# A change to a kernel

A Trainium2 kernel in raw Bass. Each change is traced through the code before it is run; then its result is given, and at the end why.

## The inputs

From the reference program:

~~~python
D_MODEL = 1024
BATCH = 1
SEQ = 512
DEPTH = 1
HEAD_DIM = 64
RWKV_HEADS = 8
RWKV_DIM = RWKV_HEADS * HEAD_DIM
LORA_W = 64
LORA_A = 64
LORA_G = 128
RWKV_COLS = 3 * RWKV_DIM + LORA_W + LORA_A + LORA_G
ATTN_PATTERNS = ((128, 1), (512, 4), (2048, 16))
ATTN_HEADS_PER_GROUP = 4
ATTN_HEADS = ATTN_HEADS_PER_GROUP * len(ATTN_PATTERNS)
ATTN_DIM = ATTN_HEADS * HEAD_DIM
ATTN_COLS = 3 * ATTN_DIM
ATTN_OUT_DIM = ATTN_HEADS_PER_GROUP * HEAD_DIM
ROT_DIM = HEAD_DIM // 4
ROPE_THETA = 500000.0
N_BRANCH = 2
IN_COLS = RWKV_COLS + ATTN_COLS + N_BRANCH * D_MODEL
MOE_GROUPS = 4
EXPERTS_PER_GROUP = 8
N_EXPERTS = MOE_GROUPS * EXPERTS_PER_GROUP
TOP_K_INNER = 2
D_EXPERT = D_MODEL // 2
MOE_BLOCK = 128
NORM_EPS = 1e-6
GN_EPS = 64e-5
DEPTH_2 = 2
CHUNK = 64
N_HEADS_A = 8
N_IDX_HEADS = 8
D_IDX = 64
TOPK_MAX = 256
Q_BLOCK = 128
N_HEADS_B = 8
N_PAST_CHUNKS = 8
BAND = (N_PAST_CHUNKS + 1) * CHUNK
REL_LO = -(CHUNK - 1)
REL_HI = 256
N_REL = REL_HI - REL_LO + 1
EPS = 1e-6
def setup_inputs(seed=0):
    out = dict(first_inputs(seed))
    for name, value in second_inputs(seed + 1).items():
        if name != "x":
            out[name + "_2"] = value
    return out
def setup_inputs(seed=0):
    import zlib
    import numpy as np
    out = dict(_drawn_inputs(seed))
    spreads = {}
    factors = {'gn_w': 2.832,
     'q_norm_g': 8.0,
     'k_norm_g': 8.0,
     'b_merge': 4.344,
     'b_router_group': 4.395,
     'b_router_expert': 3.527,
     'g_mix_2': 8.0,
     'b_in_2': 7.071,
     'qn_a_2': 8.0,
     'kn_a_2': 8.0,
     'qn_b_2': 8.0,
     'kn_b_2': 8.0,
     'rel_bias_2': 8.0,
     'g_ffn_2': 6.74}
    for name, (base, spread) in spreads.items():
        noise = np.random.default_rng([zlib.crc32(name.encode()), seed]).standard_normal(out[name].shape)
        drawn = base * np.exp(spread * noise) if base else spread * noise
        out[name] = jnp.asarray(drawn.astype(out[name].dtype))
    for name, factor in factors.items():
        out[name] = (out[name] * factor).astype(out[name].dtype)
    return out
~~~

## The kernel

This version passes the check below. Parts that the changes do not touch are left out, as marked.

~~~python
import itertools
from contextlib import ExitStack
import numpy as np
import concourse.bass as bass
from concourse import mybir
F32 = mybir.dt.float32
I32 = mybir.dt.int32
F32R = mybir.dt.float32r
BF16 = mybir.dt.bfloat16
ALU = mybir.AluOpType
ACT = mybir.ActivationFunctionType
AX = mybir.AxisListType.X
M, AD, SU, MX = ALU.mult, ALU.add, ALU.subtract, ALU.max
COPY, EXP, SIG, SQRT, SQUARE, IDENT = ACT.Copy, ACT.Exp, ACT.Sigmoid, ACT.Sqrt, ACT.Square, ACT.Identity
NEG = -1e30
SENT = -3e38
SLOTS = 64
EPS = 1e-6
# ... lines 19 to 37 left out
def constants():
# ... lines 39 to 60 left out
    half = np.arange(8, dtype=np.float32)
# ... lines 62 to 76 left out
    def up(self, name, *label, by=1):
        self.counts[name] = self.counts.get(name, 0) + by
        if label:
            self.also(name, *label)
        return self.handle(name), by
# ... lines 82 to 86 left out
    def at(self, *label):
        if not self.known:
            return None, 0
        name, value = self.known[label]
        return self.handle(name), value
    def now(self, name):
        return self.handle(name), self.counts.get(name, 0)
# ... lines 94 to 104 left out
class Engine:
    def __init__(self, e):
        self.e, self.seen = e, {}
    def wait_ge(self, sem, value):
        if value > 0 and self.seen.get(id(sem), 0) < value:
            self.seen[id(sem)] = value
            self.e.wait_ge(sem, value)
    def branch(self, flag):
        return self.e.If(self.e.value_load(flag, min_val=0, max_val=1024) > 0)
    def matmul(self, *a, **k):
        return self.e.matmul(*a, **k)
    def transpose(self, *a, **k):
        return self.e.transpose(*a, **k)
    def activation(self, *a, **k):
        return self.e.activation(*a, **k)
    def tensor_tensor(self, *a, **k):
        return self.e.tensor_tensor(*a, **k)
    def tensor_scalar(self, *a, **k):
        return self.e.tensor_scalar(*a, **k)
    def scalar_tensor_tensor(self, *a, **k):
        return self.e.scalar_tensor_tensor(*a, **k)
# ... lines 126 to 131 left out
    def tensor_copy(self, *a, **k):
        return self.e.tensor_copy(*a, **k)
    def reciprocal(self, *a, **k):
        return self.e.reciprocal(*a, **k)
    def memset(self, *a, **k):
        return self.e.memset(*a, **k)
# ... lines 138 to 153 left out
def repeat_cols(a, w):
    return a.unsqueeze(2).to_broadcast([a.shape[0], a.shape[1], w])
# ... lines 156 to 160 left out
AT_CON, AT_COLB, AT_SMALL, AT_X, AT_H, AT_RING, AT_HALF, AT_FREE, TOP = (0, 1808, 2096, 2816, 6912, 15104, 19200, 25344,
                                                                       53200)
SIDE_BANKS = (4, 5, 6, 7)
GEMM_BANKS = (0, 1, 2, 3)
def program(nc, T, out):
    ctx = ExitStack()
    marks = Marks(nc, ctx)
    up, landed, also, at, now = marks.up, marks.landed, marks.also, marks.at, marks.now
    psum = ctx.enter_context(nc.psum_tensor("psum", [128, 8, 512], F32))
    def bank(i):
        return psum[:, i, :]
# ... lines 172 to 192 left out
    n_ss, n_rs, eps, n_one = small("n_ss", 4), small("n_rs", 4), small("eps", 1), small("n_one", 1)
    n_s0 = small("n_s0", 4)
# ... lines 195 to 200 left out
    X = sb("X", AT_X, 4, 1024)
# ... lines 202 to 208 left out
    def col(name, i, n=1):
        return colb[:, COLS[name][0] + i:COLS[name][0] + i + n]
    ident, ist = K("ident"), K("ist")
# ... lines 212 to 327 left out
    mbuf = {"m1": (glog, sb("m1mF", AT_FREE + 16384 + 8192, 4, 512))}
    W_AT = (AT_FREE + 8192, AT_FREE + 12288, AT_FREE, AT_FREE + 4096, AT_RING, AT_HALF, AT_H + 4096, AT_H)
    wslot = [sb(f"wslot{i}", lo, 4096) for i, lo in enumerate(W_AT)]
    EX_AT = AT_FREE + 16384
    hT = sb("hT", AT_H, 8, 512)
    xn2 = sb("xn2", EX_AT, 4, 1024)
# ... lines 334 to 340 stand in the diff
    e1, o1, o2, t32, inv = ex("e1", 4, 32), ex("o1", 4, 32), ex("o2", 4, 32), ex("t32", 4, 32), ex("inv", 4, 4)
    p1, p2, fl, stok, gslot = ex("p1", 4), ex("p2", 4), ex("fl", 1), ex("stok", 16), ex("gslot", 16)
    ohs, rank, under = ex("ohs", 4, 32), ex("rank", 4, 32), ex("under", 4, 32)
    share, shared = ex("share", 3, 128, dt=BF16), ex("shared", 16, 2)
    ohs16, sums16, tok16 = ex("ohs16", 4, 32, dt=BF16), ex("sums16", 2, 128, dt=BF16), ex("tok16", 8, dt=BF16)
    lgT = sb("lgT", AT_HALF + 5120, 512)
    XT = [sb("XT0", AT_HALF + 5120, 8, 128), sb("XT1", EX_AT + 4096, 8, 128)]
    gg, aa = ([ex(f"{n}0", 512), sb(f"{n}1", EX_AT + 5120 + 512 * i, 512)] for i, n in enumerate(("gg", "aa")))
    aT = [sb(f"aT{u}", AT_HALF + 4096 + 512 * u, 4, 128) for u in range(2)]
    Gt = [sb(f"Gt{u}", EX_AT + 1024 * u, 1024) for u in range(2)]
    YH, YL = [sb(f"Y{n}", EX_AT + 2048 + 1024 * i, 1024, dt=F32R) for i, n in enumerate("HL")]
    SelT, row512 = sb("SelT", EX_AT + 7168, 512, dt=F32R), sb("row512", EX_AT + 7680, 8, 64)
    xnc = sb("xnc", EX_AT + 4096, 4, 1024)
# ... lines 354 to 361 left out
    n2 = col("norm2p", 0, 8)
# ... lines 363 to 525 left out
        after = {(0, 0): [],
                 (0, 1): [("U", 0), ("shift", 12), ("shift", 13)],
                 (1, 0): [("x",)],
                 (1, 1): [("tables",), ("lora", 0, 0, 0)],
                 (1, 2): [("lora", 0, 0, 1), ("early", 0, 0, "cum")],
                 (1, 3): [("U", 1), ("lora", 0, 1, 0), ("shift", 4), ("kk", 0, "squares")],
# ... lines 532 to 613 left out
    def head_steps(ci):
        norm = [("square", 0), ("square", 1), ("rsqrt",), ("scale", 0), ("scale", 1)]
# ... lines 616 to 628 left out
        for tb in range(1, 4):
# ... lines 630 to 668 left out
    def tensor_program(pe):
        free = {b: [] for b in range(8)}
        def clear(b):
            for label in free[b]:
                pe.wait_ge(*at(*label))
# ... lines 674 to 741 left out
        def norm(tag, xn):
            taken = "L" if tag == "n1" else "ht"
            for b in SIDE_BANKS:
                clear(b)
            for t in range(4):
                pe.wait_ge(*at(tag, "xn", t))
                for k in range(4):
                    i = pe.transpose(bank(SIDE_BANKS[k])[:, t * 128:(t + 1) * 128], xn[:, t, k * 128:(k + 1) * 128], ident)
                    if t == 3:
                        i.then_inc(*up("norm_pe", tag, "turn", k))
                        free[SIDE_BANKS[k]] = [(tag, taken, k)]
            to_turn.extend((tag, taken, xn, k, SIDE_BANKS) for k in range(4, 8))
# ... lines 754 to 775 left out
        def turn_up_to(last, n=4):
            while to_turn and n and to_turn[0][3] <= last:
                tag, taken, xn, k, banks = to_turn.pop(0)
                b = banks[k - 4]
                clear(b)
                for t in range(4):
                    i = pe.transpose(bank(b)[:, t * 128:(t + 1) * 128], xn[:, t, k * 128:(k + 1) * 128], ident)
                i.then_inc(*up("norm_pe", tag, "turn", k))
                free[b] = [(tag, taken, k)]
                n -= 1
        def turn(tag, Z, j, b, ready, outs):
# ... lines 787 to 1065 left out
        def a1_permute(hp, b):
            clear(b)
            pe.wait_ge(*at("a1", "J", hp))
            for r in range(4):
                i = pe.transpose(bank(b)[:, r * 128:r * 128 + 128], J1[hp][:, r:512:4], ident)
            i.then_inc(*up("at_pe", "a1", "permute", hp))
            free[b] = [("a1", "was", hp)]
        def a1_spread(hp, what, b):
            clear(b)
            pe.wait_ge(*at("a1", "factors", hp))
            for r in range(4):
                for h in range(2):
                    i = pe.matmul(bank(b)[HP[h], r:512:4], {"FA": fA1, "FB": fB1}[what][:, hp, r, h:h + 1].to_broadcast([128, 64]),
                                  ident, start=True, stop=True)
            i.then_inc(*up("at_pe", "a1", "spread", what, hp))
            free[b] = [("a1", what, hp)]
        def merge(tag, Xa, Xb, ready_a, ready_b):
            plan, wo = merges[tag]
            for n, (half, _, br, prod) in enumerate(plan):
                run(gemm(tag, ("p", n), prod, (GEMM_BANKS, SIDE_BANKS)[n % 2], "weights", (Xa, Xb)[br],
                         (ready_a, ready_b)[br]))
# ... lines 1087 to 1103 stand in the diff
                i = pe.matmul(bank(2)[:, 36 * tb:36 * tb + 36], lgT[:, tb * 128:(tb + 1) * 128], ist[:, 0:36], start=True,
                              stop=True)
            i.then_inc(*up("moe_pe", "turned_logits"))
            clear(3)
            for n in range(10):
                pe.matmul(bank(3)[:, 0:128], ident, ident, start=True, stop=True)
            pe.wait_ge(*at("lg"))
            pe.wait_ge(*at("ohs16"))
            for tb in range(4):
                for t in range(tb + 1):
                    i = pe.matmul(bank(1)[:, tb * 32:tb * 32 + 32], sums16[:, 0, :] if t == tb else sums16[:, 1, :],
                                  ohs16[:, t, :], start=t == 0, stop=t == tb)
            i.then_inc(*up("moe_pe", "ranks"))
            for b, label in enumerate(("lgT", "rank", "lg", "lg")):
                free[b] = [(label, 0) if b == 0 else (label,)]
            first_in()
            slots(0)
        def first_in():
            pe.wait_ge(*at("Sel32"))
            pe.wait_ge(*at("xnc", 4))
            for half in range(2):
# ... lines 1125 to 1131 left out
                i.then_inc(*up("moe_pe", "xt", 0, half))
                free[b] = [("XT", 0, half)]
        def slots(part):
# ... lines 1135 to 1141 left out
            i.then_inc(*up("moe_pe", "slots", part))
            free[3] = [("stok", part)]
        def slot_shares():
# ... lines 1145 to 1151 left out
            i.then_inc(*up("moe_pe", "slot_shares"))
            free[7] = [("shared",)]
        def expert_in(j):
            u = j % 2
            pe.wait_ge(*at("gathered", j))
            for half in range(2):
# ... lines 1158 to 1162 left out
                i.then_inc(*up("moe_pe", "xt", j, half))
                free[b] = [("XT", j, half)]
        def scatter(j, x):
# ... lines 1166 to 1172 left out
            i.then_inc(*up("moe_pe", "scattered", j, x))
# ... lines 1174 to 1263 left out
        def projection(L):
            tag, n_side = f"p{L}", 0
            ready = {"ki": "twice", "ka": "twice", "qi": "rope", "qa": "rope", "qb": "scale", "kb": "scale"}
            for step, *args in projection_order(L):
# ... lines 1268 to 1273 left out
                if step == "turn":
# ... lines 1275 to 1277 left out
                    Z = Zk if who in ("ki", "ka") else HEADS[who][0]
# ... lines 1279 to 1293 left out
        def ffn(L):
            tag = f"f{L}"
            for part, (ups, nk, down) in enumerate(G_ffn[L]):
                for n, (c0, w, (gate, upw)) in enumerate(ups):
                    run(gemm(tag, ("g", part, n), gate, SIDE_BANKS, "weights", x_of, lambda k: (f"n4{L}", "L", k)))
                    run(gemm(tag, ("u", part, n), upw, GEMM_BANKS, "weights", x_of))
                for n, ch in enumerate(down):
                    run(gemm(tag, ("d", part, n), ch, (SIDE_BANKS, GEMM_BANKS)[n], "tokens",
                             lambda k: (aH[:, k, :], aL[:, k, :]), lambda k, part=part: (tag, "aL", part, k)))
        pe.wait_ge(*at("consts"))
        norm("n1", n1_xn)
        handlers = {"rkv": rkv_tile, "kk": rw_kk, "lora": rw_lora, "values": rw_values, "prep": rw_prep, "bonus": rw_bonus,
                    "loop": rw_loop, "gated": rw_gated, "turned": rw_turned, "gemm": rw_gemm,
                    "turn": a1_turn, "mods": lambda: modulation(0)}
# ... lines 1308 to 1311 left out
            pe.wait_ge(*at("qk_in", who))
        handlers |= {"score": a1_score, "turn1": a1_turn1, "out1": a1_out, "joint": a1_joint, "permute": a1_permute,
                     "spread": a1_spread}
        for step, *args in attention1_order():
            if step in handlers:
# ... lines 1317 to 1323 stand in the diff
            if j == 0:
                slots(1)
                slot_shares()
            if j == 1:
                pe.wait_ge(*at("fl"))
                clear(7)
                pe.matmul(bank(7)[:, 0:1], K("ones"), fl, start=True, stop=True).then_inc(*up("moe_pe", "flagged"))
# ... lines 1331 to 1338 left out
        for L in range(2):
# ... lines 1340 to 1357 left out
            raw_norm(f"n4{L}", GEMM_BANKS, SIDE_BANKS[2:4], lambda t, L=L: (f"m2_{L}", "x", 0, t))
            ffn(L)
    def scalar_program(ac):
        done = [0]
        def split_to(n, last=LAST_WOVEN):
            while done[0] <= min(n, last):
# ... lines 1364 to 1366 left out
                    ac.wait_ge(*at("tile", half_before[m]))
                ac.activation(tile_view(halfH[half_of[m]], m), tile_view(ring[ring_of[m]], m),
                              COPY).then_inc(*up("split_act", "hsplit", m))
                done[0] += 1
        def ahead(ch, last=LAST_WOVEN):
# ... lines 1372 to 1383 stand in the diff
            for t in range(4):
                ac.wait_ge(*at(*ready(t)))
                ac.activation(xn[:, t, :], X[:, t, :], SQUARE, scale=1.0 / 32,
                              accum_out=n_ss[:, t:t + 1]).then_inc(*up("norm_act", tag, "sq", t))
                if t >= 2:
                    lo, hi = (0, 3) if t == 2 else (3, 4)
                    ac.wait_ge(*now("norm_act"))
                    ac.activation(n_rs[:, lo:hi], n_ss[:, lo:hi], SQRT,
                                  bias=eps).then_inc(*up("norm_act", tag, "root", lo))
# ... lines 1393 to 1410 stand in the diff
                    ac.wait_ge(*at(tag, "turn", k))
                    i = ac.activation(hH[:, k, :], bank(SIDE_BANKS[k % 4]), COPY, scale=scale(k))
                else:
                    ac.wait_ge(*at(tag, "ht", k))
                    i = ac.activation(hH[:, k, :], ht[:, k % 2, :], COPY)
# ... lines 1416 to 1421 stand in the diff
            for half, ready, o in ((0, first, n_s0), (1, second, n_ss)):
                for t in range(4):
                    ac.wait_ge(*at(*ready(t)))
                    cs_ = slice(512 * half, 512 * half + 512)
                    ac.activation(xn[:, t, cs_], X[:, t, cs_], SQUARE, scale=1.0 / 32,
                                  accum_out=o[:, t:t + 1]).then_inc(*up("norm_act", tag, "sq", half, t))
            ac.wait_ge(*at(tag, "sum", 0))
            ac.activation(n_rs[:, 0:3], n_ss[:, 0:3], SQRT).then_inc(*up("norm_act", tag, "root", 0))
            ac.wait_ge(*at(tag, "sq", 1, 3))
            ac.activation(n_rs[:, 3:4], n_ss[:, 3:4], SQRT, bias=n_s0[:, 3:4]).then_inc(*up("norm_act", tag, "root", 3))
            for n, ts in enumerate((slice(0, 384), slice(384, 512))):
                ac.wait_ge(*at(tag, "spread", n))
                ac.activation(xn[:, 0, ts], bank(spare[n])[:, ts], COPY).then_inc(*up("norm_act", tag, "RS", n))
            split_to(first_tile, last)
            for k in range(8):
                ac.wait_ge(*at(tag, "ht", k))
                ac.activation(hH[:, k, :], ht[:, k % 2, :], IDENT, bias=shift(k)).then_inc(*up("norm_act", tag, "H", k))
# ... lines 1439 to 1444 left out
        def rw_kk(pr, x):
            if x == "root":
                ac.wait_ge(*at("kk_sum", pr))
                ac.activation(kk_n.rearrange("p t h -> p (t h)"), bank(Y_BANK)[:, 0:8], SQRT).then_inc(*up("rw_act", "kk_sqrt", pr))
        def rw_lora(pr, d, n):
            name = ("lw", "a")[n]
            ac.wait_ge(*at("pe", pr, d, name))
            ac.activation(SL[d][name], bank(ADA_BANK), SIG,
                          bias=col(("wd0", "ag0")[n], 4 * d + pr)).then_inc(*up(f"rw_act{d}", "ev", pr, d, name))
        def rw_values(pr):
# ... lines 1455 to 1459 left out
            ac.activation(Vn[pr % 2], bank(ADA_BANK), COPY).then_inc(*up("rw_act", "Vn", pr))
        def rw_early(pr, d, x):
            A, s = f"rw_act{d}", SL[d]
            if x == "cum":
                ac.wait_ge(*at("ev", pr, d, "cum"))
                ac.activation(s["e1"], s["cum"], EXP, scale=-DECAY).then_inc(*up(A, "ev", pr, d, "e1"))
                ac.activation(s["e3"], s["cum"], EXP, scale=DECAY).then_inc(*up(A, "ev", pr, d, "e3"))
            if x == "cl":
                ac.wait_ge(*at("ev", pr, d, "cl"))
                ac.activation(s["lw"], s["lw"], EXP, scale=-DECAY).then_inc(*up(A, "ev", pr, d, "elw"))
        def rw_prep(pr, d, i):
            if 5 <= i < 8:
# ... lines 1472 to 1474 left out
                ac.activation(piece(d, name), bank(CHAIN_BANKS[d][i % 2]),
                              COPY).then_inc(*up(f"rw_act{d}", "ev", pr, d, name))
            elif i >= 14 and PRODS[i - 14][0] in BY_ACT:
                name = PRODS[i - 14][0]
                ac.wait_ge(*at("pe", pr, d, name))
                ac.activation(piece(d, name), bank(CHAIN_BANKS[d][i % 2]),
                              COPY).then_inc(*up(f"rw_act{d}", "ev", pr, d, name))
        def rw_norming(pr, i):
            if i == 4:
                ac.wait_ge(*at("var_ms", pr))
                ac.activation(var, var, SQRT).then_inc(*up("rw_act", "var_root", pr))
        def rw_turned(pr):
            ac.wait_ge(*at("y_turned", pr))
            ac.activation(yH[pr], bank(CHAIN_BANKS[1][1]), COPY).then_inc(*up("rw_act", "yH", pr))
# ... lines 1489 to 1541 left out
        def root(tag, who, ss):
# ... lines 1543 to 1553 left out
        def attention(A):
            for t in range(A.n + A.lag + 5):
                yield t
                if t < A.n and A.last(t):
# ... lines 1558 to 1561 left out
                    for h in range(2):
                        S = A.S[:, n % A.n_s, h, 0:A.width[n]]
                        ac.activation(S, S, EXP, bias=A.nm[:, n % A.n_s, h:h + 1],
                                      accum_out=A.l[:, n % 8, h:h + 1]).then_inc(*up("at_act", A.tag, "e", n, h))
# ... lines 1566 to 1606 left out
        def experts():
# ... lines 1608 to 1611 left out
            for j in range(16):
# ... lines 1613 to 1622 left out
                for n in range(2):
# ... lines 1624 to 1626 left out
                    ac.activation(YH[:, n * 512:(n + 1) * 512], bank(2 + n), COPY,
                                  scale=gslot[:, j:j + 1]).then_inc(*up("moe_act", "YH", j, n))
# ... lines 1629 to 1688 left out
        def ffn(L):
            tag = f"f{L}"
            for part, (ups, nk, down) in enumerate(G_ffn[L]):
                for n, (c0, w, (gate, upw)) in enumerate(ups):
# ... lines 1693 to 1703 left out
                    for cb in range(nb):
# ... lines 1705 to 1707 left out
                        ac.activation(aH[:, d0 + cb, :], gs[:, cb, :],
                                      COPY).then_inc(*up("ev_act", tag, "aH", part, d0 + cb))
                for ch in down:
                    ahead(ch, LAST)
        for t in (1, 3):
            ac.dma_start(X[:, t, :], T["x"][0, t * 128:(t + 1) * 128, :]).then_inc(*landed(f"x{t}", "x_in", t))
        norm("n1", n1_xn, None, lambda k: col("norm1", k), lambda t: ("x_in", t), 0, LAST_WOVEN)
        ac.wait_ge(*at("consts"))
        ac.activation(cact, col("c", 0, 8), SIG).then_inc(*up("ev_act", "c_sig"))
        def rkv_tile(ci, ti):
            split_to(G_rkv[ci].tiles[ti][0] + 2)
        def rkv_out(ci):
            for cb in range(G_rkv[ci].w // 128):
                j = G_rkv[ci].c0 // 128 + cb
                ac.wait_ge(*at("rkv", ci, cb))
                ac.activation(U[:, j, 1:513], bank(GEMM_BANKS[cb]), COPY).then_inc(*up("ev_act", "U", j))
# ... lines 1724 to 1736 left out
        def a1_exp(u):
            ac.wait_ge(*at("a1", "nm", u))
            for h in range(2):
                ac.activation(S1[:, u % NS1, h, :], S1[:, u % NS1, h, :], EXP, bias=nm1[:, u, h:h + 1],
                              accum_out=l1[:, u, h:h + 1]).then_inc(*up("at_act", "a1", "e", u, h))
        def a1_turn1(u, b):
# ... lines 1743 to 1745 left out
            ac.activation(PT1[:, u % NP1, :, :].rearrange("p h x -> p (h x)"), bank(b),
                          COPY).then_inc(*up("at_act", "a1", "pt", u))
        def a1_joint_out(hp, b):
            ac.wait_ge(*at("a1", "joint", hp))
            ac.activation(J1[hp], bank(b), COPY).then_inc(*up("at_act", "a1", "J", hp))
# ... lines 1751 to 1753 left out
        def a1_spread_out(hp, what, b):
            if what == "FB":
                ac.wait_ge(*at("a1", "spread", "FB", hp))
                ac.activation(FB1[hp], bank(b), COPY).then_inc(*up("at_act", "a1", "FB", hp))
        def a1_keep(hp):
            ac.wait_ge(*at("a1", "o", 4 * hp + 3))
            ac.activation(OA1[hp], bank(OUT_BANKS[hp]), COPY).then_inc(*up("at_act", "a1", "OA", hp))
        def a1_finish(hp):
            ac.wait_ge(*at("a1", "oF", hp))
            ac.activation(oH[hp], oF1, COPY).then_inc(*up("at_act", "a1", "oH", ("g", hp)))
        del handlers["turned"]
        handlers |= {"exp": a1_exp, "turn1": a1_turn1, "joint_out": a1_joint_out, "less": a1_shrink,
                     "spread_out": a1_spread_out, "keep": a1_keep, "finish": a1_finish, "turned_out": rw_turned}
        for step, *args in attention1_order():
            if step in handlers:
                handlers[step](*args)
# ... lines 1770 to 1776 stand in the diff
                     lambda t, L=L: ("f0", "x", 1, 0, t) if L else ("added", 15, 2 * t),
                     lambda t, L=L: ("f0", "x", 1, 1, t) if L else ("added", 15, 2 * t + 1), G_proj[L][0].tiles[0][0], LAST)
            projection(L)
            gates = beside(L)
# ... lines 1781 to 1783 left out
            merge(f"m2_{L}", lambda n, L=L: col(f"bg{L}", n), LAST)
            raw_norm(f"n4{L}", n4_xn, n4_ht, lambda k: mod[:, 24 + k:25 + k], SIDE_BANKS[2:4],
# ... lines 1786 to 1788 left out
    def vector_program(ve):
# ... lines 1790 to 1801 left out
        def norm(tag, xn, ht, scale, shift, first_tile, last):
            D = "norm_dve"
            for lo, hi, ts in ((0, 3, (0, 1)), (3, 4, (3,))):
                ve.wait_ge(*at(tag, "root", lo))
                ve.reciprocal(n_rs[:, lo:hi], n_rs[:, lo:hi]).then_inc(*up(D, tag, "rs", lo))
# ... lines 1807 to 1818 stand in the diff
                if what == "ht" and shift is not None:
                    ve.wait_ge(*at(tag, "turn", k))
                    if k > 1:
                        ve.wait_ge(*at(tag, "L", k - 2))
                    ve.tensor_scalar(ht[:, k % 2, :], bank(SIDE_BANKS[k % 4]), scale(k), shift(k), M,
                                     AD).then_inc(*up(D, tag, "ht", k))
                if what == "L":
                    ve.wait_ge(*at(tag, "H", k))
                    if shift is None:
                        i = ve.scalar_tensor_tensor(out=hL[:, k, :], in0=bank(SIDE_BANKS[k % 4]), scalar=scale(k),
                                                    in1=hH[:, k, :].bitcast(F32), op0=M, op1=SU)
                    else:
                        i = ve.tensor_tensor(hL[:, k, :], ht[:, k % 2, :], hH[:, k, :].bitcast(F32), SU)
# ... lines 1832 to 1837 stand in the diff
            ve.tensor_scalar(n_s0, n_s0, EPS, None, AD).then_inc(*up(D))
            ve.wait_ge(*now(D))
            ve.wait_ge(*at(tag, "sq", 1, 2))
            ve.tensor_tensor(n_ss[:, 0:3], n_ss[:, 0:3], n_s0[:, 0:3], AD).then_inc(*up(D, tag, "sum", 0))
            for lo, hi in ((0, 3), (3, 4)):
                ve.wait_ge(*at(tag, "root", lo))
                ve.reciprocal(n_rs[:, lo:hi], n_rs[:, lo:hi]).then_inc(*up(D, tag, "rs", lo))
# ... lines 1845 to 1848 left out
            for what, k in (("ht", 0), ("ht", 1), ("L", 0), ("ht", 2), ("L", 1), ("ht", 3), ("L", 2), ("L", 3), ("ht", 4),
                            ("ht", 5), ("L", 4), ("ht", 6), ("L", 5), ("ht", 7), ("L", 6), ("L", 7)):
                if what == "ht":
                    ve.wait_ge(*at(tag, "turn", k))
                    if k > 1:
                        ve.wait_ge(*at(tag, "L", k - 2))
                    ve.scalar_tensor_tensor(out=ht[:, k % 2, :], in0=bank(banks[k % 4]), scalar=scale(k), in1=xn[:, 0, 0:512],
                                            op0=M, op1=M).then_inc(*up(D, tag, "ht", k))
# ... lines 1857 to 1862 left out
        def rope_tables(tag):
# ... lines 1864 to 1867 left out
            ve.tensor_tensor(t_ang, repeat_cols(t_pf, 8), repeat_rows(K("invf"), 4), M).then_inc(*up(D))
# ... lines 1869 to 2043 left out
                    ve.tensor_scalar(Sn, bn, end, None, M).then_inc(*up(D, "S", pr, d, s))
# ... lines 2045 to 2087 left out
        def a1_sum(who, ci, t):
            Z, H = a1_z(ci)
# ... lines 2090 to 2092 left out
        def a1_ms(who, ci):
            Z, H = a1_z(ci)
            ve.wait_ge(*now(H_))
            ve.tensor_scalar(z_ss[:, :, 0:H], z_ss[:, :, 0:H], 1.0 / 64, EPS, M, AD).then_inc(*up(H_, "a1", who, ci, "ms"))
        def a1_scale(who, ci, t):
            Z, H = a1_z(ci)
# ... lines 2099 to 2104 left out
        def a1_gain(who, ci):
            ve.wait_ge(*at("gqk_in"))
            Z, H = a1_z(ci)
            gained(Z, H, z_g[who])
        def a1_rope_(who, ci, half):
            for n in range(2):
                ve.wait_ge(*at("t1", "sin", n))
            Z, H = a1_z(ci)
# ... lines 2113 to 2141 left out
        def rope(tag, who, Z, H, tmp, half=None):
# ... lines 2143 to 2166 left out
        def attention(A):
            D = "at_dve"
            for t in range(A.n + A.lag + 5):
                if t < A.n:
# ... lines 2171 to 2184 left out
                    for h in range(2):
                        ve.tensor_tensor_reduce(out=A.S[:, s, h, lo:hi], in0=bank(A.score_banks[t % 2][h])[:, 0:hi - lo],
                                                in1=job["pieces"][i][2][h], scale=1.0,
                                                scalar=A.mx[:, s, i - 1, h:h + 1] if i else SENT, op0=AD, op1=MX,
                                                accum_out=A.mx[:, s, i, h:h + 1]).then_inc(*up(D, A.tag, "fill", t, h))
# ... lines 2190 to 2194 left out
                if 0 <= u < A.n:
                    n, w = A.units[u][0], A.span[u][1] - A.span[u][0]
                    if A.end(u):
                        l = A.l[:, n % 8 - 3:n % 8 + 1, :]
                        ve.wait_ge(*at(A.tag, "e", n, 1))
                        ve.reciprocal(l, l).then_inc(*up(D, A.tag, "inv", A.jobs[n]["key"]))
# ... lines 2201 to 2220 left out
        def merge(tag, last):
# ... lines 2222 to 2224 left out
            for n, (half, second, br, prod) in enumerate(plan):
                gn_ = g[n]
                ahead(prod, last)
                for cb in range(4):
                    d = 4 * half + cb
                    b = bank((GEMM_BANKS, SIDE_BANKS)[n % 2][cb])
# ... lines 2231 to 2237 left out
                for cb in range(4 * second):
                    d = 4 * half + cb
                    ve.wait_ge(*at(tag, "mH", d))
                    ve.tensor_tensor(mL[:, d, :], gn_[:, cb, :], mH[:, d, :].bitcast(F32),
# ... lines 2242 to 2247 stand in the diff
                    ve.wait_ge(*at(tag, ("w", n), tb))
                    if tag == "m1":
                        ve.wait_ge(*at("x_again"))
                        ve.tensor_tensor(xs, xs, b, AD).then_inc(*up(D, tag, ("w", n), "out", tb))
# ... lines 2252 to 2255 left out
        O_ = "moe_dve"
        def first(o, n, w, mx, ix):
            ve.wait_ge(*now(O_))
            ve.tensor_tensor(n, o, repeat_rows(ix, 4), M).then_inc(*up(O_))
            ve.wait_ge(*now(O_))
            ve.tensor_reduce(mx, n, AX, MX).then_inc(*up(O_))
            ve.wait_ge(*now(O_))
# ... lines 2263 to 2280 stand in the diff
            ve.wait_ge(*now(O_))
            ve.tensor_tensor(oh, gl, repeat_cols(mxg, 4), ALU.is_equal).then_inc(*up(O_))
            first(oh, idx4, 4, fm, ix4)
            ve.wait_ge(*now(O_))
            ve.tensor_scalar(inv, oh, -1.0, -NEG, AD, M).then_inc(*up(O_))
            ve.wait_ge(*now(O_))
            ve.tensor_tensor(e1.rearrange("p t (g e) -> p t g e", g=4), el, inv.unsqueeze(3).to_broadcast([128, 4, 4, 8]),
# ... lines 2288 to 2299 left out
            ve.tensor_tensor(tmp4, gl, repeat_cols(mxg, 4), SU).then_inc(*up(O_, "pg_in"))
# ... lines 2301 to 2320 left out
        def slot_tokens(part):
# ... lines 2322 to 2326 left out
            ve.tensor_scalar(srow[:, lo:hi], stok[:, lo:hi], 512.0, None, AD).then_inc(*up(O_, "srow", part))
        def shares():
# ... lines 2329 to 2336 left out
            ve.reciprocal(pg, pg).then_inc(*up(O_))
# ... lines 2338 to 2342 left out
            ve.reciprocal(p1, p1).then_inc(*up(O_))
# ... lines 2344 to 2349 left out
            ve.tensor_tensor(o1, o1, repeat_cols(p1, 32), M).then_inc(*up(O_))
            ve.tensor_tensor(o2, o2, repeat_cols(p2, 32), M).then_inc(*up(O_))
            ve.tensor_scalar(under, under, -1.0, 1.0, M, AD).then_inc(*up(O_))
            ve.wait_ge(*now(O_))
            ve.tensor_tensor(over, o1, o2, AD).then_inc(*up(O_))
# ... lines 2355 to 2440 left out
                    ve.tensor_scalar(f_hT[:, k, :], bank(4 + k % 4), col("norm2", k), None,
                                     M).then_inc(*up("f_dve", "f_hT", k))
# ... lines 2443 to 2475 left out
        def projection(L):
            tag, n_side, n_r, D = f"p{L}", 0, 0, H_
            for step, *args in projection_order(L):
                who = args[0] if args else None
                Z, H, _ = HEADS.get(who, (None, None, None))
# ... lines 2481 to 2595 left out
        ve.tensor_tensor(om, col("mup", 0, 14), col("mun", 0, 14), AD).then_inc(*up(R_))
# ... lines 2597 to 2600 left out
        ve.tensor_tensor(cact, cact, col("c", 0, 8), M).then_inc(*up("ada_dve", "cact"))
# ... lines 2602 to 2616 left out
        def a1_fill(u):
# ... lines 2618 to 2623 left out
            for h in range(2):
                ve.tensor_tensor_reduce(out=S1[:, u % NS1, h, :], in0=bank(SCORE1[u % 2][h])[:, 0:256],
                                        in1=toe[:, MASK1[b]:MASK1[b] + 256] if kind == "near" else toe[:, 384:640],
                                        scale=1.0, scalar=SENT if kind == "near" else was1[:, hp, b, 2 * h:2 * h + 1], op0=AD,
                                        op1=MX, accum_out=mx1[:, u, h:h + 1]).then_inc(*up(D1, "a1", "fill", u, h))
# ... lines 2629 to 2639 left out
        def a1_factors(hp):
# ... lines 2641 to 2648 left out
            ve.reciprocal(B, B).then_inc(*up(D1))
# ... lines 2650 to 2666 left out
                     "finish": a1_finish, "gated_out": rw_gated, "turned_out": rw_turned}
        for step, *args in attention1_order():
            if step in handlers:
                handlers[step](*args)
# ... lines 2671 to 2677 stand in the diff
            raw_norm(f"n3{L}", n3_xn, n3_ht, lambda k: scm[:, k:k + 1], lambda k: mod[:, k:k + 1], SIDE_BANKS,
                     G_proj[L][0].tiles[0][0], LAST, (lambda: modulated(1)) if L else None)
            if L == 0:
                for n in range(2):
# ... lines 2682 to 2693 left out
            raw_norm(f"n4{L}", n4_xn, n4_ht, lambda k: scf[:, k:k + 1], lambda k: mod[:, 24 + k:25 + k], GEMM_BANKS,
                     G_ffn[L][0][0][0][2][0].tiles[0][0], LAST)
            ffn(L)
    def pool_program(po):
# ... lines 2698 to 2712 left out
        for who, src in (("q", "q_norm_g"), ("k", "k_norm_g")):
            po.dma_start(z_g[who], T[src][:, 0:16].to_broadcast([128, 16])).then_inc(*landed("gqk"))
# ... lines 2715 to 2736 left out
        for n in range(4):
            po.dma_start(glog[n], gate_rows[n].rearrange("c p t -> p c t")).then_inc(*landed(f"glog{n}", "glog_in", "m1", n))
        po.wait_ge(*at("bon", 3))
        po.wait_ge(*at("glog_in", "m1", 3))
        po.dma_start(X, T["x"][0].rearrange("(t p) d -> p t d", p=128)).then_inc(*landed("x_again", "x_again"))
        po.dma_start(wr, T["w_router"].rearrange("(k p) n -> p k n", p=128)).then_inc(*landed("router", "router_in"))
# ... lines 2743 to 2745 left out
        po.wait_ge(*at("logits"))
        for j in range(1, 16):
            po.wait_ge(*at("srow", int(j >= SLOT_PARTS[0][1])))
# ... lines 2749 to 2892 left out
        for tb in range(4):
# ... lines 2894 to 2963 left out
~~~

## The check

Each version is built for the chip and then run in the instruction-level simulator with its race detector on. The run must end, and the outputs must be finite and agree with the reference within bounds. A version can fail by a data race, a semaphore race, a deadlock, NaN or inf, wrong values, a read of memory that it has not written, or a refusal by the build. The simulator fills memory that was never written with NaN and refuses most reads of bytes that still belong to an earlier tile.

## Change 1, to the kernel above

~~~diff
--- before.py
+++ after.py
@@ -334,7 +334,7 @@
     Sel = sb("Sel", EX_AT + 4096, 4, 32 * SLOTS, dt=BF16)
     ex = Area(EX_AT + 8192, TOP - 288)
     wr = sb("wr", TOP - 288, 8, 36)
-    over, srow = ex("over", 4, 32), ex("srow", 16, dt=I32)
+    over, srow, br_rows = ex("over", 4, 32), ex("srow", 16, dt=I32), ex("br_rows", 36)
     lg, mxg, oh, idx4, tmp4, pg = ex("lg", 4, 36), ex("mxg", 4), ex("oh", 4, 4), ex("idx4", 4, 4), ex("tmp4", 4, 4), ex("pg", 4)
     ix4, fm = ex("ix4", 4), ex("fm", 4)
     top8, find = ex("top8", 4, 8), ex("find", 4, 8)
@@ -1087,17 +1087,30 @@
             for n, ch in enumerate(wo):
                 run(gemm(tag, ("w", n), ch, (GEMM_BANKS, SIDE_BANKS)[n], "tokens", lambda k: (mH[:, k, :], mL[:, k, :]),
                          lambda k: (tag, "mL", k)))
+        def raw_turn(k):
+            b = (GEMM_BANKS, SIDE_BANKS)[k // 4][k % 4]
+            clear(b)
+            for t in range(4):
+                pe.wait_ge(*at("m1", ("w", k // 4), "out", t))
+                i = pe.transpose(bank(b)[:, t * 128:(t + 1) * 128], X[:, t, k * 128:(k + 1) * 128], ident)
+            i.then_inc(*up("norm_pe", "n2", "turn", k))
+            free[b] = [("n2", "ht", k)]
         def route():
-            for b in range(4):
-                clear(b)
-            pe.wait_ge(*at("router_in"))
+            for k in range(5):
+                raw_turn(k)
+            pe.wait_ge(*at("wr_scaled"))
             for k in range(8):
-                if k % 2 == 0:
-                    turn_up_to(k + 5, 2)
                 pe.wait_ge(*at("n2", "ht", k))
                 half = slice(64 * (k % 2), 64 * (k % 2) + 36)
                 i = pe.matmul(bank(k % 2)[half, :], wr[:, k, :], hT[:, k, :], start=k < 2, stop=k >= 6)
+                if k < 3:
+                    raw_turn(5 + k)
             i.then_inc(*up("moe_pe", "logits"))
+            clear(3)
+            pe.matmul(bank(3)[:, 0:36], col("br", 0)[0:36, :].to_broadcast([36, 128]), ident[0:36, 0:36], start=True,
+                      stop=True).then_inc(*up("moe_pe", "bias_rows"))
+            free[3] = [("br_rows",)]
+            clear(2)
             for n in range(2):
                 pe.wait_ge(*at("lgT", n))
             for tb in range(4):
@@ -1317,7 +1330,6 @@
                 handlers[step](*args)
         merge("m1", lambda k: (yH[k], yL[k]), lambda k: (oH[k], oL[k]), lambda k: ("yL", k),
               lambda k: ("a1", "oL", ("g", k)))
-        norm("n2", xn2)
         route()
         for j in range(16):
             expert_up(j)
@@ -1372,12 +1384,14 @@
             split_to(ch.tiles[-1][0] + 2, last)
         def by_lane(t):
             if t == 4:
+                ac.wait_ge(*at("n2", "xn", 3))
                 o, x = aa[0].rearrange("q (t p) -> q t p", t=4), xn2[:, :, 0:1024:8]
+                ac.activation(o, x, COPY).then_inc(*up("moe_act", "xnc", t))
             else:
-                ac.wait_ge(*at("n2", "xn", t))
+                ac.wait_ge(*at("n2", "rs"))
                 o = xnc[:, t, 128:1024].rearrange("q (k p) -> q k p", k=7)
-                x = xn2[:, t, :].rearrange("q (p k) -> q k p", k=8)[:, 1:8, :]
-            ac.activation(o, x, COPY).then_inc(*up("moe_act", "xnc", t))
+                x = X[:, t, :].rearrange("q (p k) -> q k p", k=8)[:, 1:8, :]
+                ac.activation(o, x, COPY, scale=n_rs[:, t:t + 1]).then_inc(*up("moe_act", "xnc", t))
         def norm(tag, xn, ht, scale, ready, first_tile, last):
             ac.wait_ge(*at("eps"))
             ac.activation(n_one, eps, SQRT).then_inc(*up("norm_act"))
@@ -1393,18 +1407,6 @@
             ac.wait_ge(*at(tag, "rs", 0))
             ac.wait_ge(*now("norm_act"))
             ac.activation(xn[:, 2, :], X[:, 2, :], COPY, scale=n_rs[:, 2:3]).then_inc(*up("norm_act", tag, "xn", 2))
-            if tag == "n2":
-                for k in range(1, 8, 2):
-                    ac.wait_ge(*at(tag, "turn", k))
-                    ac.activation(hT[:, k, :], bank(SIDE_BANKS[k % 4]), COPY,
-                                  scale=scale(k)).then_inc(*up("norm_act", tag, "ht", k))
-                by_lane(0)
-                ac.wait_ge(*at("lgT_zero"))
-                ac.wait_ge(*at("logits"))
-                ac.activation(lgT[64:100, :], bank(1)[64:100, :], COPY).then_inc(*up("moe_act", "lgT", 1))
-                for t in range(1, 5):
-                    by_lane(t)
-                return
             split_to(first_tile, last)
             for k in range(8):
                 if ht is None:
@@ -1416,6 +1418,28 @@
                 i.then_inc(*up("norm_act", tag, "H", k))
                 if k == 3:
                     split_to(first_tile + 2, last)
+        def norm_and_logits():
+            ac.wait_ge(*at("eps"))
+            ac.activation(n_one, eps, SQRT).then_inc(*up("norm_act"))
+            for half, o in enumerate((n_s0, n_ss)):
+                for t in range(4):
+                    ac.wait_ge(*at("m1", ("w", half), "out", t))
+                    cs_ = slice(512 * half, 512 * half + 512)
+                    ac.activation(xn2[:, t, cs_], X[:, t, cs_], SQUARE, scale=1.0 / 32,
+                                  accum_out=o[:, t:t + 1]).then_inc(*up("norm_act", "n2", "sq", half, t))
+            for k in range(1, 8, 2):
+                ac.wait_ge(*at("n2", "turn", k))
+                ac.activation(hT[:, k, :], bank((GEMM_BANKS, SIDE_BANKS)[k // 4][k % 4]),
+                              COPY).then_inc(*up("norm_act", "n2", "ht", k))
+                if k == 3:
+                    ac.wait_ge(*at("n2", "sum"))
+                    ac.activation(n_rs, n_ss, SQRT).then_inc(*up("norm_act", "n2", "root"))
+            by_lane(0)
+            ac.wait_ge(*at("lgT_zero"))
+            ac.wait_ge(*at("logits"))
+            ac.activation(lgT[64:100, :], bank(1)[64:100, :], COPY).then_inc(*up("moe_act", "lgT", 1))
+            for t in range(1, 5):
+                by_lane(t)
         def raw_norm(tag, xn, ht, shift, spare, first, second, first_tile, last):
             ac.wait_ge(*at("eps"))
             ac.activation(n_one, eps, SQRT).then_inc(*up("norm_act"))
@@ -1770,7 +1794,7 @@
             if (step, *args) == ("step", N1 + 2):
                 split_to(LAST_WOVEN + 1, FIRST_OF_SECOND - 1)
         merge("m1", lambda n: col("bm", n), FIRST_OF_SECOND - 1)
-        norm("n2", xn2, None, lambda k: col("norm2", k), lambda t: ("m1", ("w", 1), "out", t), None, None)
+        norm_and_logits()
         experts()
         for L in range(2):
             raw_norm(f"n3{L}", n3_xn, n3_ht, lambda k: mod[:, k:k + 1], GEMM_BANKS[2:4],
@@ -1807,12 +1831,6 @@
                 ve.wait_ge(*now(D))
                 for t in ts:
                     ve.tensor_scalar(xn[:, t, :], X[:, t, :], n_rs[:, t:t + 1], None, M).then_inc(*up(D, tag, "xn", t))
-            if tag == "n2":
-                for k in range(0, 8, 2):
-                    ve.wait_ge(*at(tag, "turn", k))
-                    ve.tensor_scalar(hT[:, k, :], bank(SIDE_BANKS[k % 4]), scale(k), None,
-                                     M).then_inc(*up(D, tag, "ht", k))
-                return
             split_to(first_tile, last)
             for what, k in (("ht", 0), ("ht", 1), ("L", 0), ("ht", 2), ("L", 1), ("ht", 3), ("L", 2), ("L", 3), ("ht", 4),
                             ("ht", 5), ("L", 4), ("ht", 6), ("L", 5), ("ht", 7), ("L", 6), ("L", 7)):
@@ -1832,6 +1850,22 @@
                     i.then_inc(*up(D, tag, "L", k))
                 if (what, k) == ("L", 3):
                     split_to(first_tile + 2, last)
+        def norm_rows():
+            D = "norm_dve"
+            for k in range(0, 8, 2):
+                ve.wait_ge(*at("n2", "turn", k))
+                ve.tensor_copy(hT[:, k, :], bank((GEMM_BANKS, SIDE_BANKS)[k // 4][k % 4])).then_inc(*up(D, "n2", "ht", k))
+                if k == 0:
+                    ve.wait_ge(*at("n2", "sq", 0, 3))
+                    ve.tensor_scalar(n_s0, n_s0, EPS, None, AD).then_inc(*up(D))
+                    ve.wait_ge(*now(D))
+                    ve.wait_ge(*at("n2", "sq", 1, 3))
+                    ve.tensor_tensor(n_ss, n_ss, n_s0, AD).then_inc(*up(D, "n2", "sum"))
+            ve.wait_ge(*at("n2", "root"))
+            ve.reciprocal(n_rs, n_rs).then_inc(*up(D, "n2", "rs"))
+            ve.wait_ge(*now(D))
+            for t in range(4):
+                ve.tensor_scalar(xn2[:, t, :], X[:, t, :], n_rs[:, t:t + 1], None, M).then_inc(*up(D, "n2", "xn", t))
         def raw_norm(tag, xn, ht, scale, shift, banks, first_tile, last, between=None):
             D = "norm_dve"
             ve.wait_ge(*at(tag, "sq", 0, 3))
@@ -2242,6 +2276,8 @@
                                      SU).then_inc(*up(D, tag, "mL", d))
             for n, ch in enumerate(wo):
                 ahead(ch, last)
+                if (tag, n) == ("m1", 1):
+                    routing_tables()
                 for tb in range(4):
                     b = bank((GEMM_BANKS, SIDE_BANKS)[n][tb])
                     xs = X[:, tb, 512 * n:512 * n + 512]
@@ -2263,18 +2299,26 @@
             ve.tensor_tensor(n, n, repeat_cols(mx, w), ALU.is_equal).then_inc(*up(O_))
             ve.wait_ge(*now(O_))
             ve.tensor_tensor(o, o, n, M).then_inc(*up(O_))
-        def route():
+        def routing_tables():
+            ve.wait_ge(*at("router_in"))
+            ve.tensor_tensor(wr, wr, repeat_cols(col("norm2", 0, 8), 36), M).then_inc(*up(O_, "wr_scaled"))
             ve.tensor_scalar(ix4, K("iota", 0, 4), -1.0, 4.0, M, AD).then_inc(*up(O_))
             ve.tensor_copy(sums16[:, 0, :], K("before")).then_inc(*up(O_))
             ve.tensor_copy(sums16[:, 1, :], K("ones")).then_inc(*up(O_))
             ve.tensor_copy(tok16, K("tok")).then_inc(*up(O_))
             ve.memset(find, -SENT).then_inc(*up(O_))
             ve.memset(lgT, 0.0).then_inc(*up(O_, "lgT_zero"))
+        def route():
             ve.wait_ge(*at("logits"))
             ve.wait_ge(*now(O_))
-            ve.tensor_scalar(lgT[0:36, :], bank(0)[0:36, :], col("br", 0)[0:36, :], None, AD).then_inc(*up(O_, "lgT", 0))
+            ve.tensor_copy(lgT[0:36, :], bank(0)[0:36, :]).then_inc(*up(O_, "lgT", 0))
+            ve.wait_ge(*at("bias_rows"))
+            ve.tensor_copy(br_rows, bank(3)[:, 0:36]).then_inc(*up(O_, "br_rows"))
+            ve.wait_ge(*now(O_))
             ve.wait_ge(*at("turned_logits"))
-            ve.tensor_copy(lg, bank(2)[:, 0:144].rearrange("p (a b) -> p a b", a=4)).then_inc(*up(O_, "lg"))
+            for tb in range(4):
+                ve.scalar_tensor_tensor(out=lg[:, tb, :], in0=bank(2)[:, 36 * tb:36 * tb + 36], scalar=n_rs[:, tb:tb + 1],
+                                        in1=br_rows, op0=M, op1=AD).then_inc(*up(O_, *(("lg",) * (tb == 3))))
             gl, el = lg[:, :, 0:4], lg[:, :, 4:36].rearrange("p t (g e) -> p t g e", g=4)
             ve.wait_ge(*now(O_))
             ve.tensor_reduce(mxg, gl, AX, MX).then_inc(*up(O_))
@@ -2671,7 +2715,7 @@
             if (step, *args) == ("step", N1 + 2):
                 split_to(LAST_WOVEN + 1, FIRST_OF_SECOND - 1)
         merge("m1", FIRST_OF_SECOND - 1)
-        norm("n2", xn2, None, lambda k: col("norm2", k), None, None, None)
+        norm_rows()
         route()
         experts()
         for L in range(2):
~~~

### Trace

1. The hunks in order.
- `br_rows`: 36 words added to the `ex` area.
- PE `raw_turn`/`route`: raw X is transposed into banks 0–7, logits go to banks 0 and 1, a bias matmul goes to bank 3, and there is a new wait on `wr_scaled`.
- PE `norm("n2", xn2)` is removed.
- ACT `by_lane` reads X scaled by `n_rs` in lanes 0 to 3.
- The ACT n2 branch is replaced by `norm_and_logits`, with half-row squares into `n_s0` and `n_ss`.
- The DVE n2 branch is replaced by `norm_rows`.
- DVE `merge` calls `routing_tables()` at `("m1", 1)`, before the second half's evacuation. It scales `wr` and writes `ix4`, `sums16`, `tok16`, `find` and `lgT`.
- DVE `route` uses a raw copy, `br_rows`, and four `scalar_tensor_tensor` ops into `lg`.

2. Algebra. The old logits were wr·(norm2·rs·X)+br. The new ones are rs·((wr·norm2)·X)+br. `wr` is [128,8,36], and `repeat_cols(col("norm2", 0, 8), 36)` is [128,8,36]. The bias matmul contracts 36 partitions of a broadcast br column with `ident[0:36, 0:36]`, so every row of the [128,36] output is br. The two row halves in `lgT` (0:36 and 64:100) are still summed through `ist[:, 0:36]`. Then `lg[:, tb]` = bank 2 slice × `n_rs[:, tb]` + `br_rows`, with tokens on partitions, as `n_rs` is laid out. The values agree.

3. Operand rules. The new `scalar_tensor_tensor` has one PSUM input (bank 2) and one SBUF input. The Trainium skill's PSUM page allows one PSUM tensor input to a VectorE instruction, so this is legal. Squares, copies and transposes are of kinds already printed. `br_rows` adds 36 words to an `ex` area of 2992 words (49920 to 52912). Growth is small.

4. Do the PE banks collide? `raw_turn(0)` to `(3)` use banks 0–3 and wait for `("w", 0)` out; `raw_turn(4)` uses bank 4 and waits for `("w", 1)` out. Logit k=0 writes bank 0 after `at("n2", "ht", 0)`, which is the copy that empties bank 0. k=1 writes bank 1 after ht 1. After k=0,1,2 come turns 5,6,7 in banks 5,6,7. k=7 is the last, with `stop`. The bias calls `clear(3)`, meaning ht 3; the turned logits call `clear(2)`, meaning ht 2; the warm-up matmuls call `clear(3)`, meaning `br_rows`. Every bank change has a wait on its reader.

5. Can the engines wait in a ring? DVE does ht 0, then waits for sq 0,3 and sq 1,3. ACT issues all eight squares before ht 1, and they need only merge outputs, which DVE issued earlier. ACT waits for `sum` after ht 3; DVE gives `sum` before ht 2. Turn 5 needs only ht 0, turn 6 ht 1, turn 7 ht 2. DVE's `root` wait comes after ht 6, while ACT issues root before ht 5. `br_rows` needs `bias_rows`, which PE issues before waiting on `lgT`. No cycle shows. `router_in` is now waited on in the merge; its printed Pool waits are on `bon` and `glog_in`, both ahead of that point.

6. Statistics. `n_s0` gets EPS, then `now(D)`, then `n_ss` gains `n_s0`, then ACT takes the root, DVE the reciprocal, `now(D)`, and the xn2 writes follow. ACT's `by_lane` waits for `rs`. The early squares write xn2 as a dump; DVE's xn2 writes come after `root`, which follows all the squares. `by_lane` now reads X in lanes 0 to 3, and the expert path behind `first_in` waits for `xnc` 4, issued last on ACT. This is ordered.

7. Early xn2 writes. Squares of half 0 now run after `("w", 0)` out, while the second projection may still run on PE. Does xn2 (41728 to 45824) cover something PE then reads? PE reads `mH`, `mL` and the split weights; the allocations of `mH` and `mL` are left out, so nothing is decided here. `hT` is written only after turn k, which sits behind the projection on PE; the TensorE page has matmuls completing in program order, so that part holds.

8. Moved table writes. `ix4`, `sums16`, `tok16` and `find` lie in the area from 49920, shared with `m1mF` (49920 to 51968). Merge waits `at(tag, "mH", d)` for its d before the output loop, and DVE's own merge arithmetic is earlier in its queue. No printed PE read of `m1mF` exists.

9. `lgT` is `sb("lgT", AT_HALF + 5120, 512)`: words 24320 to 24832. AT_HALF to AT_FREE is 19200 to 25344, 6144 words, named for the half buffers that receive the split weights: `ac.activation(tile_view(halfH[half_of[m]], m), ...)`. Who still uses them when `ve.memset(lgT, 0.0)` runs? Before the change, the memset stood behind DVE's n2 norm, reached only after every `("w", 1)` output had been evacuated, hence after the last projection matmul. That protection is gone.

10. Trip n=1 of the merge loop: `ahead(ch, last)` has DVE split weights up to `ch.tiles[-1][0] + 2` or the cap (ACT's `ahead` prints that form). Then `routing_tables()` waits only on `router_in`, a load unconnected with PE's weight reads, and zeroes `lgT`. Only afterwards comes `ve.wait_ge(*at(tag, ("w", n), tb))`, the wait for PE. So the last tiles of the second projection have just been split and PE need not have read them. Slot rotation (`half_before[m]`) guarantees only that each slot's previous tile was consumed.

11. The exact half slot layout is left out. The printed addresses give it a region of exactly 6144 words; three pairs of 1024-word H and L tiles would fill it, and the last 1024 words, where `lgT` starts, would then be part of the third pair. Under such a layout a slot recently filled for `wo` covers 24320. ACT's H splits of the last tiles are unordered with this memset too.

12. Does any line close it? `lgT_zero` orders readers of `lgT` after the memset, not the memset after PE. `x_again` and `router_in` are loads. None waits on PE's second projection. The Trainium overview calls unsynchronised concurrent access a hazard, since engines are independent.

13. Weighing: routing arithmetic, banks and waits hold. The foremost fault expected is the early `lgT` memset against PE's reads of split weights in the AT_HALF region, a data race that could also corrupt the projection. Some doubt stays, because the half buffers' placement is not printed.

Verdict before the run: it fails with a data race (chance of passing: 33 in 100).

### Result

The version failed with a data race.

~~~text
RaceCondition: Single-core race (core 0)
WRITE(lgT_222) without proper synchronization with prior op READ(halfL2_83) which is PE instruction #5880, but this WRITE is only synchronized with PE instructions through #5860.
Prior Instruction I-6797 :  PE Matmult out=[dt.float32@psum_set+3584:[[4096, 128], [1, 512]]] in=[dt.float32r@halfL2_83_set:[[1024, 128], [1, 512]], dt.float32r@mH_176_set+1408:[[4096, 128], [1, 128]]] start_tensor_calc=False stop_tensor_calc=False tile_size=(128, 128) tile_position=(0, 0) 
Current Instruction I-22085 : DVE Memset out=[dt.float32@lgT_222_set:[[512, 128], [1, 512]]] mode=Const constant=0  update:S[moe_dve]++1
~~~

## Trying a fix

Steps 9 to 11 found it: `lgT_222` is the early `lgT` memset, I-22085 on DVE, and `halfL2_83` is the split-weight tile read by PE #5880. DVE was synchronized only through #5860. The memset must follow all `("w", 1)` waits; the other table writes may stay early.

~~~diff
--- before.py
+++ after.py
@@ -2308,6 +2308,6 @@
             ve.tensor_copy(tok16, K("tok")).then_inc(*up(O_))
             ve.memset(find, -SENT).then_inc(*up(O_))
+        def route():
             ve.memset(lgT, 0.0).then_inc(*up(O_, "lgT_zero"))
-        def route():
             ve.wait_ge(*at("logits"))
             ve.wait_ge(*now(O_))
~~~

DVE reaches `route` after all four `("w", 1)` waits, so every projection read precedes the memset. ACT still waits for `lgT_zero`, and DVE's `now(O_)` precedes its own `lgT` copy. PE produces `logits` without needing the zeroing, so no waiting ring appears; tile sizes do not change. The remaining risk is a second overlap among the other early table writes or early `xn2` squares, whose neighbours are partly left out. Chance of passing: 80 in 100.

The patched version passed the check.

The run confirms the moved memset and that nothing else stops this version; the patched version was not run on a chip. This cures the fault: DVE zeroes `lgT` only after PE has finished the second projection. It gives up the early zeroing, which now also stands behind `norm_rows`; a place just before `norm_rows` would have the same `("w", 1)` waits, untested. The other early table writes stay and passed with it.

## Why change 1 failed

A wait on a load that was not itself ordered after PE's reads orders nothing against them. Memory that a matmul reads may be overwritten by another engine only after a wait that covers that matmul: on it, on a later matmul, or on other work that is itself ordered after it. The rule comes from the message and from the overview page of the Trainium skill. In the original kernel DVE had waited for all the `("w", 1)` outputs before `route()` zeroed `lgT`. On a chip the zeros could replace low weight parts still in use (not run).

The trace in hindsight. The forecast was right. Steps 9 and 10 decided it.

Step 11's layout was a guess, since the placement is left out; the message confirms that a 1024-word row, `halfL2_83`, overlaps `lgT`. Its addition, "ACT's H splits of the last tiles are unordered with this memset too", is unsupported: the message names an L buffer, and with six 1024-word tiles filling 6144 words the 512 words of `lgT` likely stay inside that one.

Step 10's DVE `ahead` is also left out. Steps 7 and 8 left `mH`/`mL` placement and the reuse of `m1mF` partly open; the patched version keeps those writes and passes.

To carry over. When a clear is moved ahead of a wait on a matmul's output, check which buffers share its address range and whether the matmuls that read them are still covered by a remaining wait on the clearing engine.
